# A change to a kernel

A Trainium2 kernel in raw Bass. Each change is traced through the code before it is run; then its result is given, and at the end why.

## The inputs

From the reference program:

~~~python
D_MODEL = 1024
BATCH = 1
SEQ = 256
DEPTH = 2
GRID_W = 64
CTX_LEN = 256
D_MIX = 1024
HEAD_DIM = 64
EPS = 1e-6
A_GROUPS = 4
A_WIDTH = A_GROUPS * HEAD_DIM
CHUNK = 128
B_HEADS = 8
B_KV_HEADS = 2
B_GROUP = B_HEADS // B_KV_HEADS
B_WIDTH = B_HEADS * HEAD_DIM
B_KV_WIDTH = B_KV_HEADS * HEAD_DIM
Q_BLOCK = 128
ATTN_SCALE = HEAD_DIM ** -0.5
ROPE_THETA = 10000.0
HALF_ROT = HEAD_DIM // 2
ROPE_FREQS = HALF_ROT // 2
C_HEADS = 4
C_WIDTH = C_HEADS * HEAD_DIM
M_CHUNK = 128
F_BIAS_LO = 3.0
F_BIAS_HI = 6.0
SPLIT_SIZES = (A_WIDTH, A_WIDTH, A_WIDTH,
               B_WIDTH, B_KV_WIDTH, B_KV_WIDTH, B_WIDTH,
               C_WIDTH, C_WIDTH, C_WIDTH, C_WIDTH, C_WIDTH, 4 * C_HEADS)
D_IN = 3 * A_WIDTH + 2 * B_WIDTH + 2 * B_KV_WIDTH + 5 * C_WIDTH + 4 * C_HEADS
N_MIXERS = 2
N_A_LAYERS = (DEPTH + 1) // 2
N_B_LAYERS = DEPTH // 2
ATTN_SCALE_2 = HEAD_DIM ** -0.5
A_DILATED = ((128, 1), (512, 4), (2048, 16))
A_N_GROUPS = 3
B_HEADS_2 = D_MODEL // HEAD_DIM
def setup_inputs(seed=0):
    out = dict(first_inputs(seed))
    for name, value in second_inputs(seed + 1).items():
        if name != "x":
            out[name + "_2"] = value
    return out
def setup_inputs(seed=0):
    import zlib
    import numpy as np
    out = dict(_drawn_inputs(seed))
    spreads = {}
    factors = {'b_ada': 4.506,
     'g_norm': 5.502,
     'b_s': 8.0,
     'g_q': 8.0,
     'g_k': 8.0,
     'g_head': 8.0,
     'norm_mix_2': 8.0,
     'norm_ffn_2': 4.813,
     'rel_bias_2': 4.696,
     'a_q_norm_2': 8.0,
     'a_k_norm_2': 8.0,
     'b_f_bias_2': 8.0,
     'b_q_norm_2': 8.0,
     'b_k_norm_2': 8.0,
     'router_group_b_2': 7.751,
     'router_expert_b_2': 8.0}
    for name, (base, spread) in spreads.items():
        noise = np.random.default_rng([zlib.crc32(name.encode()), seed]).standard_normal(out[name].shape)
        drawn = base * np.exp(spread * noise) if base else spread * noise
        out[name] = __import__('jax').numpy.asarray(drawn.astype(out[name].dtype))
    for name, factor in factors.items():
        out[name] = (out[name] * factor).astype(out[name].dtype)
    return out
~~~

## The kernel

This version passes the check below. Parts that the changes do not touch are left out, as marked.

~~~python
from contextlib import ExitStack
import numpy as np
import concourse.bass as bass
from concourse import mybir
F32 = mybir.dt.float32
F32R = mybir.dt.float32r
ALU = mybir.AluOpType
ACT = mybir.ActivationFunctionType
AX = mybir.AxisListType
D = 1024
KB = D // 128
T = 4
# ... lines 13 to 29 left out
MOE_UNITS = [(x, t) for x, (s, _) in enumerate(EXPERTS) for t in PLACES[s]]
MOE_ITEMS = [(0, 0), (0, 1)] + [it for x in range(1, N_EXP) for it in ((x, 0), (x, 1), (x - 1, 2))] + [(N_EXP - 1, 2)]
R_HOT, R_G16, R_LOGITS = 72, 192, 256
CHUNKS = [(3072, 3344), (1024, 1536), (512, 1024), (0, 512), (2048, 2560), (2560, 3072), (1536, 2048)]
CTX_LAST = [(3328, 3344), (1280, 1536), None, None, (2304, 2560), (2560, 2816), None]
VC, VCC, VC2, VG, VNM, VNF, VBS = 0, 8, 16, 24, 40, 56, 72
NVA = 80
K_ID, K_J, K_U, K_L, K_MU, K_ML, K_ONE, K_COS, K_SIN, K_W4, K_EPS, K_D1, K_D2, K_D3, K_H, K_SIDES, K_SUM = \
    0, 128, 256, 384, 512, 640, 768, 896, 1024, 1152, 1156, 1157, 1165, 1168, 1192, 1208, 1210
NK = 1230
# ... lines 40 to 47 stand in the diff
SIDE_CHUNK = (6, 5)
# ... lines 49 to 54 stand in the diff
        for half in range(2):
            items.append((kind, layer, lo, hi, half))
    for c in range(4):
        chunk("ada", 0, c * 512, c * 512 + 512)
    chunk("win", 0, *CHUNKS[0])
    for n in range(len(CHUNKS)):
        if n + 1 < len(CHUNKS):
            items.append(("win", 0, *CHUNKS[n + 1], 0))
        for kind, layer, c in MODS_BEHIND[0].get(n, ()):
            chunk(kind, layer, c * 512, c * 512 + 512)
        if n + 1 < len(CHUNKS):
            items.append(("win", 0, *CHUNKS[n + 1], 1))
    for c in MODS_DURING[0]:
# ... lines 68 to 73 stand in the diff
            chunk(kind, layer, c * 512, c * 512 + 512)
    for c in MODS_DURING[1]:
        chunk("ada2", 0, c * 512, c * 512 + 512)
    for n in range(2):
        chunk("wout", 1, n * 512, n * 512 + 512)
    for half in range(2):
        for g in range(3):
            for part in range(3):
                lo = g * 3072 + part * 1024 + half * 512
                chunk("awin", 0, lo, lo + 512)
            chunk("ada2", 1, (6 * half + g) * 512, (6 * half + g) * 512 + 512)
        for c in range(6 * half + 3, 6 * half + 6):
            chunk("ada2", 1, c * 512, c * 512 + 512)
    for half in range(2):
        for n in range(2):
            items.append(("awout", 0, n * 512, n * 512 + 512, half))
    items.append(("moe", 0))
    items.append(("bwf", 0))
    for c in range(6):
        chunk("bwin", 0, c * 512, c * 512 + 512)
    for half in range(2):
        for n in range(2):
            items.append(("bwout", 0, n * 512, n * 512 + 512, half))
    items.append(("moe", 1))
    return items
def build(nc, A, out):
    es = ExitStack()
    with es:
# ... lines 102 to 106 left out
        X = sb("X", T * D).rearrange("p (t d) -> p t d", t=T)
        xt_at = nc.sbuf_base
        assert xt_at == ring_at + 4 * (RING * SLOT + T * D)
        XT = sb("XT", KB * 512).rearrange("p (k n) -> p k n", k=KB)
# ... lines 111 to 127 left out
        GRf = sb("GR", 2 * D)
        GR = GRf.rearrange("p (s d) -> p s d", s=2)
        GF = GR[:, 1, :]
# ... lines 131 to 150 left out
        Ef = sb("E", 2 * 768)
        E = Ef.rearrange("p (a n) -> p a n", a=2)
# ... lines 153 to 160 left out
        WB = [split(f"WB_{i}", 2048, at).rearrange("p (c s n) -> p c s n", c=2, s=2)
              for i, at in enumerate((gr_at, pt_at + 4 * 1024))]
# ... lines 163 to 169 left out
        ps = es.enter_context(nc.psum_tensor("ps", [128, 4096], F32))[:, :]
        hankel = nc.dram_tensor("hankel", [2, 3, 48, HANKEL], F32).ap()
        def bank(b, lo=0, hi=512):
            return ps[:, b * 512 + lo:b * 512 + hi]
# ... lines 174 to 200 left out
        def S(name):
            if name not in sem:
                sem[name] = es.enter_context(nc.semaphore(name))
            return sem[name]
# ... lines 205 to 208 left out
        for name in ("const_in", "rows_in", "rows_late", "x_in", "oh_in", "chain_dve", "chain_act", "pe_freed", "dve_freed",
                     "vec_T", "vec_cols", "silu_e", "silu_done", "ada_sums", "ada_cols", "mods_done",
                     "sq_sum", "xs", "xs_T", "xt_act", "xt_dve", "proj", "evict", "a2d", "d2a", "p2d", "d2p",
                     "p2a", "a2p", "row_scores", "row_max", "row_sum", "row_log", "max_rows", "max_T", "shift_rows", "scores", "probs",
                     "pv", "o_used", "xs_hi", "xs_lo", "w0_hi", "w0_lo", "rounded", "gate_rows", "gate_rows_sb", "yT", "yT_act", "yT_dve", "outp", "out_first", "wo_hi", "wo_lo", "wo_lo_dve", "o_hi", "o_lo", "hk_ps", "hk_sb", "hk_out", "hk_in",
# ... lines 214 to 216 left out
                     "groups", "perm_T", "perm_T_sb", "px", "px_act", "px_dve", "lf_abs", "lf_ln", "lf", "cums", "cums_sb", "x_tile", "gained", "moe_y", "yg", "y_rows", "logits_T", "logits_sb",
# ... lines 218 to 222 left out
            def up(self, name, k=1):
                self.n[name] = self.n.get(name, 0) + k
                return self.n[name]
            def at(self, name):
                return self.n.get(name, 0)
        flat = []
        for it in items:
            flat += [it + item for item in MOE_ITEMS] if it[0] == "moe" else [it]
        index = {}
        for n, it in enumerate(flat):
            index[it] = n
# ... lines 234 to 238 left out
        for n, it in enumerate(flat):
            per_slot[n % RING] += 2 if it[0] == "moe" and it[3] < 2 else 1
            fills.append(per_slot[n % RING])
        def dma_item(sp, n):
# ... lines 243 to 247 left out
            else:
                kind, layer, lo, hi, half = it
                w = A[{"ada": "w_ada", "ada2": "w_ada_2", "win": "w_in", "wout": "w_out", "awin": "a_w_in_2",
# ... lines 251 to 254 left out
        released, units, outs, dve_items, ada_items, mixed = [], 0, 0, 0, 0, 0
        units_at = {}
        for n, it in enumerate(flat):
            kind = it[0]
            if kind == "ada":
                ada_items += 1
                released.append(("ada_used", ada_items))
                continue
            if kind == "ada2":
                dve_items += 1
                released.append(("dve_freed", dve_items))
                continue
            first = len(it) < 5 or it[4] == 0
            if kind == "win":
                if first:
                    units += T if it[1] == 0 or CTX_LAST[CHUNKS.index(it[2:4])] else 2
                    if it[1] == 0:
                        released.append(("win_used", 7 * CHUNKS.index(it[2:4]) + 4))
                        continue
            elif kind in ("awin", "bwin"):
# ... lines 275 to 277 left out
                mixed += 1
                released.append(("b_lo", 4 * mixed))
                continue
            elif kind == "bwf":
                units += 2
            elif kind == "wout":
                if first:
# ... lines 285 to 292 stand in the diff
                    released.append(("out_first", 1 + (kind == "bwout")))
                else:
                    outs += 3 if it[2] == 0 else 1
                    released.append(("outp", outs))
                continue
            else:
                released.append(("w_lo", 48 * it[1] + MOE_ITEMS.index(it[2:4]) + 1))
                continue
            released.append(("proj", units))
        def used(n):
            r = released[n]
            return [(S(name), value) for name, value in (r if isinstance(r, list) else [r])]
        ADA_ORDER = [(0, ch) for ch in range(4)] + [it[1:] for n in range(7) for it in MODS_BEHIND[0].get(n, ())]
        def ada_index(l, ch):
            return ADA_ORDER.index((l, ch))
# ... lines 308 to 313 left out
        def unit_moe(i, x, t):
            return 20 * i + MOE_UNITS.index((x, t)) + 1
# ... lines 316 to 323 left out
        PMT = GR[:, 1, 0:512].rearrange("p (n t j) -> p n t j", n=2, t=2)
# ... lines 325 to 327 left out
        def _(sp):
# ... lines 329 to 341 left out
            def late_rows():
# ... lines 343 to 351 left out
                for a, name in enumerate(("a_q_norm_2", "a_k_norm_2", "b_q_norm_2", "b_k_norm_2")):
# ... lines 353 to 357 left out
            while n < len(flat):
# ... lines 359 to 377 left out
                if part < 2:
                    d4 = slot(n).rearrange("p (k w n) -> p k w n", k=4, w=2)
                    for w, name in enumerate(("w_gate_2", "w_up_2")):
# ... lines 381 to 387 left out
            for t in LAT:
                sp.wait_ge(S("x_tile"), X_MOE[1] - 3 + t)
                sp.dma_start(out[0, (t - 2) * 128:(t - 1) * 128, :], X[:, t, :]).then_inc(S("out_done"), 16)
# ... lines 391 to 397 left out
        O = X[:, 0:2, :].rearrange("p t (k n) -> p (t k) n", n=256)
# ... lines 399 to 410 left out
        def out_block(kind, q):
            k, n = q // 2, q % 2
            it = index[(kind, 0, n * 512, n * 512 + 512, k // 4)]
# ... lines 414 to 424 left out
        def released_block(q):
            ch, k = q // 8, q % 8
            return ("b_used", 7 * ch + k + 1) if k < 7 else ("proj", mixer_units(ch))
        def mixer_units(ch):
            first = "awin" if ch < 18 else "bwin"
            at = [m for m, it in enumerate(flat) if it[0] == first][0]
            return units_at[at] + 2 * (ch if ch < 18 else ch - 18)
        def block_weights(kind, l, chunks, k, n):
            lo = chunks[n][1]
            it = index[(kind, l, lo, lo + 512, k // 4)]
            return slot(it)[:, 512 * (k % 4):512 * (k % 4) + 512], it
        rounded = split("rounded", 400, p_at + 4 * 12672)
        def win_block(q):
            lo, hi = CHUNKS[q // 8]
            w, k = hi - lo, q % 8
            it = index[("win", 0, lo, hi, k // 4)]
            cols = slice((k % 4) * w, (k % 4) * w + w)
            return it, slot(it)[:, cols], WH[:, q % 4, 0:w], WL[:, it % RING, cols]
        def win_block_used(q):
            return ("win_used", 7 * (q // 8) + q % 8 + 1) if q % 8 < 7 else ("proj", T * (q // 8 + 1))
        jrev = rounded[:, 0:128]
        ident_r, causal, both = rounded[:, 0:128], [rounded[:, 128:256], rounded[:, 256:384]], rounded[:, 384:400]
        PB = [Ef[:, 0:1024], PTf[:, 0:1024]]
        SHIFT1 = [split(f"SHIFT1_{n}", 512, p_at + 4 * (2 * n * D_IN + AV)) for n in range(2)]
        PB2 = Ef.rearrange("p (u i n) -> p u i n", u=2, i=2)
# ... lines 450 to 457 left out
        def row_steps(l):
            return [(g, t, a) for g, group in enumerate(GROUPS[l]) for t, a in max_steps(group)]
# ... lines 460 to 466 left out
        def forget_chunks():
            return [(kind, 1024 * a + 512 * h, (FQT[:, 4 * h:4 * h + 4, :], FKT[:, 4 * h:4 * h + 4, :],
                                                 FV[:, :, h, 64:1088].rearrange("p t (h n) -> p t h n", h=8)[:, :, :, 0:64])[a])
                    for a, kind in enumerate("qkv") for h in range(2)]
        def pool_block2(pool):
# ... lines 472 to 477 left out
            pool.wait_ge(S("x_tile"), X_BLOCK1)
# ... lines 479 to 493 left out
            pool.wait_ge(S("x_tile"), X_MOE[0])
# ... lines 495 to 499 left out
        def act_block2(act, c, link, norm, transposed_rows, evict, from_dve, rstd_small, exponentials, row_sums, row_logs, gate_rows_out, s_):
# ... lines 501 to 521 left out
            def qkv(item_kind, chunks, first, gain, beside=None):
# ... lines 523 to 530 left out
                def out(kind, dst, t):
                    if kind == "v":
                        evict(dst[:, t, :], lambda b: b)
                    else:
                        u = c.up("evict") - 1
                        act.wait_ge(S("proj"), u + 1)
                        s_.activation(PTf[:, 512 * t:512 * t + 512], bank(u % 4), ACT.Copy)
                        s_.activation(Ef[:, 512 * t:512 * t + 512], bank(u % 4), ACT.Square).then_inc(S("evict"), 1)
# ... lines 539 to 609 left out
            def moe(i):
                link(s_.activation(warm, eps, ACT.Sqrt))
                act.wait_ge(S("x_tile"), c.up("x_tile"))
# ... lines 613 to 618 left out
                act.wait_ge(S("x_tile"), c.up("x_tile"))
# ... lines 620 to 655 left out
                s_.activation(GR[:, 1, 0:512], bank(2), ACT.Copy).then_inc(S("perm_T_sb"), 1)
# ... lines 657 to 693 left out
        def dve_block2(dve, c, invert_rstd, link, to, tt, ts, from_act, from_pe, ada_ops, ada_cols, pending, mods, norm, row_max, split_max, columns_of, out_proj, v):
# ... lines 695 to 711 left out
            def qkv(item_kind, chunks, first, mod=None, beside={}):
                ops = iter(())
# ... lines 714 to 717 left out
                for n in range(len(chunks) + 1):
                    if before in ("q", "k"):
                        for t in range(2):
                            dve.wait_ge(S("evict"), c.up("evict"))
# ... lines 722 to 731 left out
                    if mod and n % 3 == 2:
                        ops = ada_ops("ada2", 1, mod[n // 3])
# ... lines 734 to 764 left out
            def moe(i):
# ... lines 766 to 855 left out
                def sorted_tokens(half):
                    for k in range(4 * half + 1, 4 * half + 4, 2):
                        dve.wait_ge(S("px"), 8 * i + k + 1)
                        v.tensor_scalar(XT[:, k, 0:256], bank(k, 0, 256), A2[:, i, 1, k:k + 1], M2[:, i, 24 + k:25 + k],
                                        ALU.mult, ALU.add).then_inc(S("px_dve"), 1)
# ... lines 861 to 884 left out
                def gated(place, n):
                    cols = slice(512 * n, 512 * n + 512)
                    tt(YG[:, place, cols], bank(4 + 2 * place + n), GR[:, 0, cols], ALU.mult).then_inc(S("yg"), 1)
# ... lines 888 to 921 left out
                    to("x_tile", ins)
# ... lines 923 to 940 left out
            def dilated_attention(half):
                chunks = range(6 * half + 3, 6 * half + 6)
                ops = (op for ch in chunks for op in ada_ops("ada2", 1, ch))
# ... lines 944 to 989 left out
                dve.wait_ge(S("ada_cols"), c.at("ada") + 3)
# ... lines 991 to 1042 left out
            dve.wait_ge(S("evict"), c.up("evict", 2))
# ... lines 1044 to 1061 left out
        def pe_block2(pe, c, mm, tp, keep_warm, ada, norm_by_tile, unit, project, from_dve, head, max_rows_transposed, row_bank, gate_rows, out_proj, gate_sets):
# ... lines 1063 to 1067 left out
            def qkv(item_kind, chunks, first, x, mod=False, beside={}):
# ... lines 1069 to 1073 left out
                for n in range(len(chunks)):
                    us = [c.up("proj") - 1 for _ in range(2)]
                    pe.wait_ge(S("evict"), us[1] - 3)
                    for k in range(8):
# ... lines 1078 to 1082 left out
                        for t in range(2):
                            ins = passes(bank(us[t] % 4), lambda s: tokens[n][t][:, s, k],
                                         lambda s: b[:, s], k == 0, k == 7)
                            if k == 7:
                                ins.then_inc(S("proj"), 1)
# ... lines 1088 to 1104 left out
                pe.wait_ge(S("evict"), c.at("proj"))
                pe.wait_ge(S("a2p"), c.at("a2p"))
            def out_part(kind, g_col, pairs_ready):
# ... lines 1108 to 1125 left out
                for u, t, n in us:
                    products(u, t, n, range(4, 8)).then_inc(S("outp"), 1)
            def moe(i):
                complete = c.up("x_tile", 2)
# ... lines 1130 to 1134 left out
                pe.wait_ge(S("x_tile"), complete - 1)
                transposes(2, range(4, KB))
                mm(bank(7, 64, 84), ones, C_E[i], start=True, stop=True)
                pe.wait_ge(S("x_tile"), complete)
# ... lines 1139 to 1283 left out
            def dilated_attention(half):
# ... lines 1285 to 1307 left out
                def scores_of(u):
# ... lines 1309 to 1312 left out
                    blocks = ((0, 256, 0, 0), (256, 384, 1, 128)) if g == 0 else ((0, 128, 0, 0), (128, 256, 1, 128))
# ... lines 1314 to 1492 left out
        def _(pool):
# ... lines 1494 to 1520 left out
            for l in range(2):
                tiles = slice(0, T) if l == 0 else slice(2, T)
                for half, w in enumerate((CQ, CV)):
                    pool.wait_ge(S("bz_tanh"), 2 * l + half + 1)
                    e, x = P[:, tiles, w:w + 256], P[:, tiles, BZ + 256 * half:BZ + 256 * half + 256]
                    nc.gpsimd.tensor_scalar(e, e, 0.5, 0.5, ALU.mult, ALU.add).then_inc(S("chain_pool"), 1)
# ... lines 1527 to 1537 left out
        def _(act):
            c = Count()
            s_ = nc.scalar
            def link(ins):
                ins.then_inc(S("chain_act"), 1)
                act.wait_ge(S("chain_act"), c.up("chain_act"))
# ... lines 1544 to 1580 left out
            def normalized_rows(tiles):
                roots_ready()
                for t in tiles:
                    act.wait_ge(S("x_tile"), c.up("x_tile"))
# ... lines 1585 to 1590 left out
            def twice_normalized_rows():
                roots_ready()
                for t in LAT:
                    y = XS[:, t - 2, :]
                    act.wait_ge(S("x_tile"), c.up("x_tile"))
                    s_.activation(XS[:, t, :], X[:, t, :], ACT.Square, accum_out=ss[:, t:t + 1]).then_inc(S("a2d"), 1)
# ... lines 1597 to 1636 left out
            def evict(dst, src):
                u = c.up("evict") - 1
                act.wait_ge(S("proj"), u + 1)
                s_.activation(dst, src(bank(u % 4)), ACT.Copy).then_inc(S("evict"), 1)
# ... lines 1641 to 1713 left out
            def block1(l):
# ... lines 1715 to 1735 left out
                act.wait_ge(S("evict"), c.at("evict"))
# ... lines 1737 to 1761 left out
        def _(dve):
            c = Count()
            v = nc.vector
            def link(ins):
                ins.then_inc(S("chain_dve"), 1)
                dve.wait_ge(S("chain_dve"), c.up("chain_dve"))
            def to(name, ins):
                ins.then_inc(S(name), 1)
                dve.wait_ge(S(name), c.up(name))
            def tt(out_, a, b, op):
                return v.tensor_tensor(out_, a, b, op)
# ... lines 1773 to 1793 left out
            pending = []
            def ada_ops(kind, l, ch):
                a_ = c.up("ada_dve")
                assert kind == "ada2"
                sides = ((0, 16),)
                for half in range(2):
                    n = index[(kind, l, ch * 512, ch * 512 + 512, half)]
                    item_ready(dve, n)
                    w = slot(n).rearrange("p (k n) -> p k n", k=4)
                    for kk in range(4):
                        k = half * 4 + kk
                        for s, col in sides:
                            o, sc = acc[:, a_ % 2, a_ // 2 % 2, :], silu_c[:, col + k:col + k + 1]
                            if k == 0:
                                ins = v.tensor_scalar(o, w[:, kk, :], sc, None, ALU.mult)
                            else:
                                ins = v.scalar_tensor_tensor(o, w[:, kk, :], sc, o, ALU.mult, ALU.add)
                            if (kk, s) != (3, len(sides) - 1):
                                link(ins)
                                yield
                    to("dve_freed", ins)
                    yield
            def ada(kind, l, ch):
                for _ in ada_ops(kind, l, ch):
                    pass
                ada_cols()
                a = c.up("ada") - 1
                pending.append((kind, l, ch, a, bank(6 + a % 2, 0, 8)))
            def ada_cols():
                if pending:
                    kind, l, ch, a, b = pending.pop()
                    dve.wait_ge(S("ada_cols"), a + 1)
                    src = b.rearrange("p (s j) -> p s j", s=2)
                    if kind == "ada":
                        link(tt(M1[:, l, :, 4 * ch:4 * ch + 4], src,
                                rows(VB[:, l * 24 + 4 * ch:l * 24 + 4 * ch + 4], 2), ALU.add))
                    else:
                        link(tt(M2[:, l, 4 * ch:4 * ch + 4], src[:, 0, :],
                                VD[:, l * 48 + 4 * ch:l * 48 + 4 * ch + 4], ALU.add))
# ... lines 1833 to 1842 left out
            def mods(kind, l):
# ... lines 1844 to 1850 left out
                else:
                    for s, (at, col) in enumerate(((VNM, 8), (VNF, 32))):
                        ins = v.scalar_tensor_tensor(A2[:, l, s, :], M2[:, l, col:col + 8], 1.0,
                                                     VA[:, at + 8 * l:at + 8 * l + 8], ALU.add, ALU.mult)
# ... lines 1855 to 1857 left out
            def invert_rstd(tiles):
                r_ = rstd[:, tiles[0]:tiles[-1] + 1]
                from_act()
                to("d2a", v.reciprocal(r_, r_))
# ... lines 1862 to 1864 left out
            def transposed_block(k, tiles, scale, shift, dst=None):
                dve.wait_ge(S("xs_T"), c.up("xs_T", 2))
                for s in ((0, 1) if len(tiles) == 4 else (0,)):
                    lo, hi = (256, 512) if s == 0 else (0, 256)
                    ins = v.tensor_scalar(XT[:, k, lo:hi] if dst is None else dst[:, k, :], bank(k, lo, hi), scale(s)[:, k:k + 1],
                                          shift(s)[:, k:k + 1], ALU.mult, ALU.add)
# ... lines 1871 to 1893 left out
            def gelu_part(tiles):
                n = len(tiles)
                x = P[:, tiles[0]:tiles[0] + n, 0:512]
                e = Ef[:, 0:n * 512].rearrange("p (t n) -> p t n", t=n)
# ... lines 1898 to 1903 left out
            def qk_norm(l):
                for t in range(T):
                    h0 = 0 if (l == 0 or t >= 2) else 8
                    x = P[:, t, BQ + 64 * h0:BV]
                    e = Ef[:, 64 * h0:640]
                    link(tt(e, x, x, ALU.mult))
                    link(v.reduce_sum(hs[:, 10 * t + h0:10 * t + 10], e.rearrange("p (h d) -> p h d", d=HD), AX.X))
# ... lines 1911 to 1913 left out
                for t in range(T):
# ... lines 1915 to 1921 left out
                    if t >= 2:
                        cos = K[:, K_COS + 64 * (t - 2):K_COS + 64 * (t - 1)]
                        sin = K[:, K_SIN + 64 * (t - 2):K_SIN + 64 * (t - 1)]
                        e1 = Ef[:, 0:640].rearrange("p (h d) -> p h d", d=HD)
# ... lines 1926 to 1931 left out
                        link(tt(x, e1, PTf[:, 0:640].rearrange("p (h d) -> p h d", d=HD), ALU.add))
# ... lines 1933 to 1936 left out
            def gates(l):
                g = gtmp.rearrange("p (t n) -> p t n", t=T)
                link(tt(g, P[:, :, CG:CG + 16], rows(BG[:, l, :], T), ALU.add))
# ... lines 1940 to 1948 left out
            def layer_norm_v(L):
# ... lines 1950 to 1952 left out
                for t in range(n):
                    link(v.reduce_sum(m[:, t], x[:, t], AX.X))
                link(ts(lnm[:, 0:4 * n], lnm[:, 0:4 * n], 1.0 / HD))
                for t in range(n):
                    link(tt(x[:, t], x[:, t], bc(m[:, t], HD), ALU.subtract))
                    e = Ef[:, 0:256].rearrange("p (g d) -> p g d", g=4)
                    link(tt(e, x[:, t], x[:, t], ALU.mult))
                    ins = v.reduce_sum(s[:, t], e, AX.X)
# ... lines 1961 to 1967 left out
            def post(l, ci, L):
                if ci == 0:
                    gates(l)
                    silu_part(CZ, CZ + 256, L, Ef)
                elif ci == 2:
                    qk_norm(l)
                elif ci == 3:
                    silu_part(AZ, AZ + 256, L, Ef)
# ... lines 1976 to 1979 left out
                elif ci == 5:
# ... lines 1981 to 1984 left out
                    silu_part(CO, CO + 256, L, Ef, sigmoid=True)
            def row_max(o, bank_, x):
# ... lines 1987 to 1989 left out
                for n, src in enumerate(parts):
                    ins = v.tensor_reduce(o[n], src, AX.X, ALU.max, negate=True)
# ... lines 1992 to 2000 left out
            def columns_of(kind, l, ch, b):
                pending.append((kind, l, ch, c.up("ada") - 1, b))
                ada_cols()
            def attention_block1(l, gate_exponents):
                groups, chunks, steps = GROUPS[l], MODS_DURING[l], row_steps(l)
                ops = (op for ch in chunks for op in ada_ops("ada2", 0, ch))
# ... lines 2007 to 2035 left out
                for g, (_, blocks, _) in enumerate(groups):
                    for kb in range(blocks):
                        if 8 + u < len(steps):
                            step(8 + u)
                        next(ops, None)
                        if u == 4 and len(steps) > 8:
                            columns_of("ada2", 0, chunks[0], bank(5, 0, 8))
# ... lines 2043 to 2052 left out
                        next(ops, None)
                        u += 1
                c.up("scores", u)
                finals(len(groups) - 1)
                for _ in ops:
                    pass
                for ch in chunks[done:]:
# ... lines 2060 to 2076 stand in the diff
                    dve.wait_ge(S("gf_in"), 16)
                to("gained", tt(y, X[:, t, :], GF, ALU.mult))
                from_act()
                to("d2a", ts(NM[:, t:t + 1], ss[:, t:t + 1], EPS / D, EPS * EPS))
                from_act()
                to("d2a", v.reciprocal(rstd[:, t:t + 1], rstd[:, t:t + 1]))
                from_act()
                link(v.reciprocal(rstd[:, t - 2:t - 1], rstd[:, t - 2:t - 1]))
                link(ts(X[:, t, :], y, rstd[:, t - 2:t - 1]))
            def block1(l):
                def sums_and_gated_values(L):
# ... lines 2088 to 2093 left out
                    to("d2p", v.tensor_copy(Ef[:, 0:512], bank(5)))
                    from_pe()
                    to("d2p", v.reduce_max(zmax, bank(4, 64, 192)[0:32, :], AX.X))
                    from_pe()
                    for g in range(4):
                        src = ps[:, 2560 + 64 * n * g:2560 + 64 * n * (g + 1)].rearrange("p (t d) -> p t d", t=n)
                        u = P[:, L[0]:L[0] + n, AU + 64 * g:AU + 64 * g + 64]
                        link(v.scalar_tensor_tensor(u, src, VA[:, VBS + 4 * l + g:VBS + 4 * l + g + 1], u,
                                                    ALU.add, ALU.mult))
# ... lines 2103 to 2112 left out
                for k, (lo, hi) in enumerate(CHUNKS):
                    for kind, layer, ch in MODS_BEHIND[l].get(k, ()) if l == 1 else ():
                        ada(kind, layer, ch)
                    units = 4 if (l == 0 or CTX_LAST[k]) else 2
                    if k == 6 and l == 1:
                        ada_cols()
                        to("d2p", v.memset(gtmp[:, 0:1], 0.0))
                    before = [[it[1:] for it in MODS_BEHIND[0].get(k - n, ())] if l == 0 else [] for n in (1, 2)]
                    for it in before[0]:
                        ada_copy(*it)
                    dve.wait_ge(S("evict"), c.up("evict", units))
                    if before[1]:
                        ada_sums(3 + k, before[1])
                    if k == 6 and l == 0:
                        mods("ada", 1)
# ... lines 2128 to 2138 left out
                for q in range(8):
                    if q % 4 >= 2 or l == 0:
# ... lines 2141 to 2143 left out
                        to("d2p", tt(z4, src, rows(mask[q // 4], 4), ALU.add))
                        link(v.reduce_max(MX[:, 4 * q:4 * q + 4], z4, AX.X))
                def gate_exponents():
# ... lines 2147 to 2149 left out
                    for j in range(4):
                        link(tt(t3[:, :, j, :], m3[:, :, j, :], z3[:, :, j, :], ALU.max))
                        link(tt(m3[:, :, j + 1, :], t3[:, :, j, :], b3[:, :, j, :], ALU.add))
# ... lines 2153 to 2158 left out
                    link(tt(expm, BB[:, 0:32], MT, ALU.add))
# ... lines 2160 to 2162 left out
                if l == 1:
                    mods("ada2", 0)
# ... lines 2165 to 2189 left out
                c.up("evict", 14)
# ... lines 2191 to 2193 left out
            def head_sums(l, tiles):
                x3 = P[:, 0 if l == 0 else 2:T, CQ:CK]
                for t in tiles:
# ... lines 2197 to 2199 left out
                    link(v.reduce_sum(hs[:, 4 * t:4 * t + 4], e, AX.X))
            def states(l):
# ... lines 2202 to 2207 left out
                for j in (1, 2):
                    link(tt(STATES[j + 1], STATES[j], bc(decay2[:, j - 1], 65), ALU.mult))
                    ins = tt(STATES[j + 1], STATES[j + 1], products_of_keys(j), ALU.add)
# ... lines 2211 to 2213 left out
            def mlstm(l):
# ... lines 2215 to 2229 left out
                def normalized(n):
# ... lines 2231 to 2235 left out
                    to("num_used", tt(e, e, num, ALU.add) if j else v.tensor_copy(e, num))
# ... lines 2237 to 2243 left out
                    else:
                        link(tt(e[:, :, 0:64], e[:, :, 0:64], bc(dn, 64), ALU.mult))
                        link(tt(h, h, e[:, :, 0:64], ALU.add))
# ... lines 2247 to 2265 left out
            invert_rstd(range(T))
# ... lines 2267 to 2270 left out
            mods("ada", 0)
            block1(0)
            block1(1)
            dve_block2(dve, c, invert_rstd, link, to, tt, ts, from_act, from_pe, ada_ops, ada_cols, pending, mods, norm, row_max, split_max, columns_of, out_proj, v)
        @block.tensor
        def _(pe):
# ... lines 2277 to 2290 left out
            def ada(sides, to=None):
                a, n = c.up("ada") - 1, c.up("ada_dve")
                pe.wait_ge(S("dve_freed"), 2 * n)
                to = bank(6 + a % 2, 0, 8) if to is None else to
                for s in range(sides):
                    for j in range(4):
                        ins = mm(to[:, 4 * s + j:4 * s + j + 1], acc[:, n % 2, n // 2 % 2, 128 * j:128 * j + 128],
                                 ones[:, 0:1], start=True, stop=True)
                ins.then_inc(S("ada_cols"), 1)
            def ada_rows(l, ch):
                a = ada_index(l, ch)
                for half in range(2):
                    n = index[("ada", l, 512 * ch, 512 * ch + 512, half)]
# ... lines 2304 to 2320 left out
            def norm(tiles, blocks=range(KB)):
                for k in blocks:
# ... lines 2323 to 2332 left out
            def norm_by_tile(tiles, before_sum=0, before_last=0, before_chunks=0):
                complete = c.up("x_tile", len(tiles))
                last = 128 * tiles[-1]
                def warm_blocks(blocks):
                    for k in blocks:
                        keep_warm(1, k, 128, last)
                def transposes(t, blocks):
                    for k in blocks:
# ... lines 2341 to 2347 left out
                pe.wait_ge(S("x_tile"), complete)
# ... lines 2349 to 2358 left out
            def unit(fill):
                u = c.up("proj") - 1
                if u >= 4:
                    pe.wait_ge(S("evict"), u - 3)
                fill(bank(u % 4)).then_inc(S("proj"), 1)
            def project(b, t, its, lo, hi, width, kk=4, lhs=lambda kb, t: XT[:, kb, 128 * t:128 * t + 128], blocks=range(KB)):
                for half, n in enumerate(its):
                    item_ready(pe, n)
                    w = slot(n)[:, 0:kk * width].rearrange("p (k n) -> p k n", k=kk)
                    for k in range(kk):
                        if half * kk + k not in blocks:
                            continue
                        ins = mm(b[:, 0:hi - lo], lhs(half * kk + k, t), w[:, k, lo:hi],
                                 start=(half == 0 and k == 0), stop=(half == len(its) - 1 and k == kk - 1))
                return ins
            def project_split(n, behind):
                w = CHUNKS[n][1] - CHUNKS[n][0]
                us = [c.up("proj") - 1 for _ in range(T)]
                for k in range(KB):
# ... lines 2378 to 2382 left out
                    for t in range(T):
                        if k == 0 and us[t] >= 4:
                            pe.wait_ge(S("evict"), us[t] - 3)
# ... lines 2386 to 2389 left out
                        if k == KB - 1:
                            ins.then_inc(S("proj"), 1)
                    if k < KB - 1:
                        ins.then_inc(S("win_used"), 1)
                    if n == SIDE_CHUNK[0] and k in (1, 3, 5):
                        behind[k // 2]()
# ... lines 2396 to 2412 left out
            def attention_block1(l):
                groups, chunks = GROUPS[l], MODS_DURING[l]
                units = [(g, kb) for g, (_, blocks, _) in enumerate(groups) for kb in range(blocks)]
                steps = row_steps(l)
                def step(n):
                    g, t, a = steps[n]
                    t0, blocks, kv = groups[g]
                    b = row_bank(n, 8, True)
                    for t in (0, 1) if t is None else (t,):
                        for i in range(2):
                            o = bank(b + i) if blocks == 4 else bank(b + i, 256 * t, 256 * t + 256)
                            ins = mm(o, QT[head(i), 2 * kv + a, 128 * (t0 + t):128 * (t0 + t) + 128],
                                     KT[head(i), kv, 0:128 * blocks], start=True, stop=True)
# ... lines 2426 to 2438 left out
                def values(u):
                    g, kb = units[u]
                    _, blocks, kv = groups[g]
# ... lines 2442 to 2444 left out
                    for i in range(2):
                        ins = mm(bank(4)[head(i), :], P[:, kb, BV + 64 * kv:BV + 64 * kv + 64], PB[u % 2][:, 512 * i:512 * i + 512],
                                 start=(kb == 0), stop=(kb == blocks - 1))
# ... lines 2448 to 2459 left out
                for u, (g, kb) in enumerate(units):
# ... lines 2461 to 2468 left out
                    if u == 4 and len(steps) > 8:
                        ada(1, bank(5, 0, 8))
# ... lines 2471 to 2477 left out
                for _ in chunks[1 if len(steps) > 8 else 0:]:
                    ada(1)
            def gate_rows(cols):
                for s, col in enumerate(cols):
                    for k in range(KB):
                        ins = mm(ps[:, 2048 + 1024 * s + 128 * k:2048 + 1024 * s + 128 * k + 128],
                                 col[:, k:k + 1].to_broadcast([128, 128]), ident, start=True, stop=True)
# ... lines 2485 to 2505 stand in the diff
                units, done = mlstm_units(l), 8 * l
                def tile_and_rows(n):
                    j, d = units[n]
                    t = tile_of(j, d)
                    return slice(128 * t, 128 * t + 128), t, 4 * d + j, d, j
                def queries_by_keys(n):
# ... lines 2512 to 2559 left out
                        numerators(n - 2)
                if l == 0:
                    keep_warm(1, 4)
            def block1(l):
                L = list(range(T)) if l == 0 else list(LAT)
                n = len(L)
                pe.wait_ge(S("mods_done"), l + 1)
                if l == 0:
                    norm(range(T), range(6, KB))
                else:
                    norm_by_tile(range(T), before_last=5, before_chunks=3)
                def sums_and_groups():
                    from_dve()
                    for d in range(2):
                        mm(bank(4, 16 * d, 16 * d + 16), tri[d], LF[:, 16 * d:16 * d + 16], start=True, stop=True)
                    mm(bank(4, 32, 64), ones, LF, start=True, stop=True).then_inc(S("p2d"), 1)
                    for g in range(4):
                        ins = tp(bank(5, 128 * g, 128 * g + 128), WS[:, l, g, :])
                    ins.then_inc(S("p2d"), 1)
                def columns_and_mixed_values():
                    from_dve(2)
                    tp(bank(4, 64, 192)[0:32, :], Z).then_inc(S("p2d"), 1)
                    for g in range(4):
                        ins = mm(ps[:, 2560 + 64 * n * g:2560 + 64 * n * (g + 1)].rearrange("p (t d) -> p t d", t=n),
                                 Ef[:, 128 * g:128 * g + 128], P[:, L[0]:L[0] + n, AV + 64 * g:AV + 64 * g + 64],
# ... lines 2585 to 2590 left out
                behind = (sums_and_groups, columns_and_mixed_values, largest)
                for k, (lo, hi) in enumerate(CHUNKS):
                    its = [index[("win", l, lo, hi, h)] for h in range(2)]
                    if l == 0:
                        project_split(k, behind)
                    for t in range(T) if l == 1 else ():
                        r = (lo, hi) if (l == 0 or t >= 2) else CTX_LAST[k]
                        if r:
                            unit(lambda b: project(b, t, its, r[0] - lo, r[1] - lo, hi - lo))
                        if k == SIDE_CHUNK[1] and t >= 1:
                            behind[t - 1]()
                    if l == 0:
                        if k > 1:
# ... lines 2604 to 2612 stand in the diff
                        from_dve()
                    for h in range(4):
                        ins = mm(bank((4, 7)[q % 2], 128 * h, 128 * h + 128),
                                 Z[:, 4 * q + h:4 * q + h + 1].to_broadcast([128, 128]), ident, start=True, stop=True)
                    ins.then_inc(S("p2d"), 1)
                z_rows = list(enumerate(q for q in range(8) if q % 4 >= 2 or l == 0))
# ... lines 2619 to 2636 left out
                if l == 0:
                    pe.wait_ge(S("evict"), c.at("proj"))
                    keep_warm(1, 0)
                from_dve(2)
                pe.wait_ge(S("evict"), c.at("proj"))
# ... lines 2642 to 2680 left out
            pe_block2(pe, c, mm, tp, keep_warm, ada, norm_by_tile, unit, project, from_dve, head, max_rows_transposed, row_bank, gate_rows, out_proj, gate_sets)
def constants():
# ... lines 2683 to 2694 left out
        for half, at in ((0, s // 64), (1, s % 64)):
# ... lines 2696 to 2708 left out
    for i in (0, 64):
        for j in range(8):
            k[i + j, K_D1 + j] = k[i + 8 + j, K_D1 + j] = 1
        for block, t in enumerate((0, 1, 1)):
# ... lines 2713 to 2716 left out
    for g, (window, dil) in enumerate(DILATION):
# ... lines 2718 to 2740 left out
~~~

## The check

Each version is built for the chip and then run in the instruction-level simulator with its race detector on. The run must end, and the outputs must be finite and agree with the reference within bounds. A version can fail by a data race, a semaphore race, a deadlock, NaN or inf, wrong values, a read of memory that it has not written, or a refusal by the build. The simulator fills memory that was never written with NaN and refuses most reads of bytes that still belong to an earlier tile.

## Change 1, to the kernel above

~~~diff
--- before.py
+++ after.py
@@ -40,8 +40,9 @@
 HANKEL = 384
 DILATION = ((128, 1), (512, 4), (2048, 16))
 MODS_BEHIND = ({0: (('ada', 0, 4), ('ada', 0, 5)), 1: (('ada', 1, 0),), 2: (('ada', 1, 1), ('ada', 1, 2)), 3: (('ada', 1, 3),), 4: (('ada', 1, 4), ('ada', 1, 5))},
-               {0: (('ada2', 0, 3),), 1: (('ada2', 0, 4),), 2: (('ada2', 0, 5),), 3: (('ada2', 0, 6),), 4: (('ada2', 0, 7),), 5: (('ada2', 0, 8),), 6: (('ada2', 0, 9),)})
+               {n: (('ada2', 0, 5 + n),) for n in range(5)})
 MODS_DURING = ((0, 1, 2), (10, 11))
+MODS_OUT = (3, 4)
 GROUPS = ([(2, 4, 0), (2, 4, 1), (0, 2, 0), (0, 2, 1)], [(2, 4, 0), (2, 4, 1)])
 UNITS_BLOCK1 = 20
 OUTPUTS_BLOCK1 = 6
@@ -49,6 +50,8 @@
 def max_steps(group):
     t0, blocks, _ = group
     return [(t, a) for t in range(2) for a in range(2)] if blocks == 4 else [(None, a) for a in range(2)]
+def output_order(tiles):
+    return [(t, n) for n in range(2) for t in tiles] if len(tiles) == T else [(t, n) for t in tiles for n in range(2)]
 def ring_items():
     items = []
     def chunk(kind, layer, lo, hi):
@@ -68,6 +71,8 @@
         chunk("ada2", 0, c * 512, c * 512 + 512)
     for n in range(2):
         chunk("wout", 0, n * 512, n * 512 + 512)
+    for c in MODS_OUT:
+        chunk("ada2", 0, c * 512, c * 512 + 512)
     for n, (lo, hi) in enumerate(CHUNKS):
         chunk("win", 1, lo, hi)
         for kind, layer, c in MODS_BEHIND[1].get(n, ()):
@@ -285,8 +290,7 @@
                     if it[2] == 0:
                         units += 14
                     outs += T if it[1] == 0 else 2
-                tiles = T if it[1] == 0 else 2
-                released.append(("outp", outs + tiles - 1 if it[2] == 0 else outs))
+                released.append(("outp", outs + 1 if it[1:3] == (1, 0) else outs))
                 continue
             elif kind in ("awout", "bwout"):
                 if first:
@@ -2060,17 +2064,28 @@
                     columns_of("ada2", 0, ch, bank(6 + c.at("ada") % 2, 0, 8))
             def out_proj(tiles, side, behind=None):
                 dve.wait_ge(S("gate_rows_sb"), c.up("gate_rows_sb", len(set(side(t) for t in tiles))))
-                for t in tiles:
-                    for n in range(2):
-                        u = c.up("outp") - 1
-                        dve.wait_ge(S("outp"), u + 1)
-                        x = X[:, t, n * 512:n * 512 + 512]
-                        to("outp_used", tt(Ef[:, 0:512], bank((u + 2) % 4), GR[:, side(t), n * 512:n * 512 + 512], ALU.mult))
-                        ins = tt(x, x, Ef[:, 0:512], ALU.add)
-                        if n == 0:
-                            link(ins)
-                    to("x_tile", ins)
-                    (behind or (lambda t: invert_rstd([t])))(t)
+                ops = (ada_ops("ada2", 0, ch) for ch in MODS_OUT)
+                for i, (t, n) in enumerate(output_order(tiles)):
+                    if len(tiles) == T:
+                        if i in (0, 5):
+                            chunk_ops = next(ops)
+                        if i < 4 or i > 4:
+                            for _ in range(2 if i < 4 else 3):
+                                next(chunk_ops, None)
+                        if i in (3, 7):
+                            ada_cols()
+                            a = c.up("ada") - 1
+                            pending.append(("ada2", 0, MODS_OUT[i // 4], a, bank(6 + a % 2, 0, 8)))
+                    u = c.up("outp") - 1
+                    dve.wait_ge(S("outp"), u + 1)
+                    x = X[:, t, n * 512:n * 512 + 512]
+                    to("outp_used", tt(Ef[:, 0:512], bank((u + 2) % 4), GR[:, side(t), n * 512:n * 512 + 512], ALU.mult))
+                    ins = tt(x, x, Ef[:, 0:512], ALU.add)
+                    if n == 0:
+                        link(ins)
+                    else:
+                        to("x_tile", ins)
+                        (behind or (lambda t: invert_rstd([t])))(t)
             def twice_inverted(t):
                 y = XS[:, t - 2, :]
                 if t == LAT[0]:
@@ -2485,21 +2500,22 @@
                     ins.then_inc(S("gate_rows"), 1)
             def out_proj(kind, l, tiles, lhs, last_blocks=None):
                 pe.wait_ge(S("evict"), c.at("proj"))
-                for t in tiles:
-                    for n in range(2):
-                        its = [index[(kind, l, n * 512, n * 512 + 512, h)] for h in range(2)]
-                        u = c.up("outp") - 1
-                        if u - outp0[0] >= 4:
-                            pe.wait_ge(S("outp_used"), u - 3)
-                        b = bank((u + 2) % 4)
-                        if last_blocks and u == outp0[0]:
-                            project(b, t, its, 0, 512, 512, lhs=lhs, blocks=range(6))
-                            last_blocks()
-                            pe.wait_ge(S("evict"), c.at("proj"))
-                            ins = project(b, t, its, 0, 512, 512, lhs=lhs, blocks=range(6, 8))
-                        else:
-                            ins = project(b, t, its, 0, 512, 512, lhs=lhs)
-                        ins.then_inc(S("outp"), 1)
+                for i, (t, n) in enumerate(output_order(tiles)):
+                    its = [index[(kind, l, n * 512, n * 512 + 512, h)] for h in range(2)]
+                    u = c.up("outp") - 1
+                    if u - outp0[0] >= 4:
+                        pe.wait_ge(S("outp_used"), u - 3)
+                    b = bank((u + 2) % 4)
+                    if last_blocks and u == outp0[0]:
+                        project(b, t, its, 0, 512, 512, lhs=lhs, blocks=range(6))
+                        last_blocks()
+                        pe.wait_ge(S("evict"), c.at("proj"))
+                        ins = project(b, t, its, 0, 512, 512, lhs=lhs, blocks=range(6, 8))
+                    else:
+                        ins = project(b, t, its, 0, 512, 512, lhs=lhs)
+                    ins.then_inc(S("outp"), 1)
+                    if len(tiles) == T and i in (4, 7):
+                        ada(1)
                 outp0[0] = c.at("outp")
             outp0, gate_sets = [0], [0]
             def mlstm(l):
@@ -2604,9 +2620,7 @@
                             ada_row_cols([it[1:] for it in MODS_BEHIND[0][k - 2]])
                         for it in MODS_BEHIND[0].get(k, ()):
                             ada_rows(*it[1:])
-                    if l == 1 and k > 0:
-                        ada(1)
-                    if l == 1 and k == 6:
+                    if l == 1 and k - 1 in MODS_BEHIND[1]:
                         ada(1)
                 def rows_of_z(n_, q):
                     if n_ >= 2:
~~~

### Trace

1. Hunks in order.
   - `MODS_BEHIND[1]` becomes keys 0..4 for chunks 5..9. `MODS_OUT = (3, 4)` is new.
   - `output_order` is new: n is outer for four tiles, t is outer otherwise.
   - `ring_items`: chunks 3 and 4 of ada2 stand behind wout of layer 0.
   - `released`: wout counts on `outp`.
   - DVE `out_proj`: new order, ada2 arithmetic on `acc`, `pending`, PSUM banks 6 and 7, semaphores `dve_freed` and `ada_cols`.
   - PE `out_proj`: new order, `ada(1)` after i = 4 and i = 7.
   - PE `block1`: `ada(1)` only where `k - 1 in MODS_BEHIND[1]`.

2. Does the ada2 order agree everywhere? The ring has 0,1,2, then wout, then 3,4, then 5..9 behind win chunks 0..4, then 10,11. DVE consumes 0,1,2 in attention, 3,4 in `out_proj`, and 5..9 in the loop over CHUNKS. PE's `ada(1)` runs twice in `out_proj`, then at k = 1..5, five times. The old code ran it at k = 1..6 plus once more, seven times. Two moved and five stayed, so the counts agree.

3. Releases. At layer 0, n = 0 is used by units 1..4 and n = 1 by units 5..8, so the releases are 4 and 8. At layer 1 `outs` is 10 at n = 0; the units are (2,0),(2,1),(3,0),(3,1) = 9..12, and the last use of n = 0 is 11 = `outs + 1`. n = 1 gives 12. These are right.

4. Can the ring lock up? RING is left out, but the old order needed all four wout items resident before it released any (n = 0 only at 7), so RING is at least 4. Let w be the first wout item. With RING = 4, chunk 3 (w+4, w+5) needs `outp` 4. PE reaches that without any `outp_used`, since only units with `u - outp0[0] >= 4` wait for it. Chunk 4 (w+6, w+7) needs `outp` 8. DVE first wants it at i = 5, after five `outp_used`, while PE's eighth unit needs four. A larger RING asks for less. This closes.

5. The generator. `ada_ops` yields 4 times per half, 8 per chunk. For i = 0..3, 2 each makes 8, so both `dve_freed` increments for chunk 3 are issued. For i = 5, 6, 7, 3 each makes 9 calls; the ninth ends it through `next(..., None)`. The object made at i = 0 serves until `next(ops)` at i = 5. PE's `ada(1)` behind i = 4 waits for `dve_freed` of chunk 3, which DVE gives at i = 3 after only three outputs. PE's second waits for chunk 4, given at DVE's i = 7 before the wait for the eighth `outp`. DVE's `ada_cols()` at i = 7 waits for PE's first `ada(1)`, issued before units i = 5..7. There is no cycle.

6. Banks while `out_proj` runs. Outputs use banks 0..3 by `bank((u + 2) % 4)`. `ada` writes `bank(6 + a % 2, 0, 8)`. `gate_rows` for two sides fills columns 2048 onward (banks 4,5) and 3072 onward (banks 6,7). Could `ada` overwrite the gate rows? DVE first waits `gate_rows_sb` for both sides, only then issues chunk 3's arithmetic, and PE waits for that through `dve_freed`. So the copy out of banks 6 and 7 is finished. This closes.

7. X and residual order. `(t, 0)` ends in `link(ins)`; `(t, 1)` ends in `to("x_tile", ins)`. Each tile raises `x_tile` once, at i = 4..7, after both halves. Ef is rewritten only after `link` or `to` has waited for its reader. `invert_rstd` follows each tile as before.

8. Who reads chunk 3? At i = 3 DVE calls `ada_cols()` and appends chunk 3. At i = 7 `ada_cols()` pops it, waits for its increment, and copies its four columns of PSUM into M2. Between PE's writing at i = 4 and this read, PE issues units 5..7 in banks 0..3, then `ada(1)` for chunk 4 in the bank of other parity. Chunk 3 survives.

9. Who reads chunk 4, and what happens to its bank first? At i = 7 DVE executes `pending.append(("ada2", 0, MODS_OUT[i // 4], a, bank(6 + a % 2, 0, 8)))`. `out_proj` then does `tt`, `x_tile` and `invert_rstd`, with no `ada_cols()`. The next printed `ada_cols()` is inside `ada(kind, layer, ch)` for chunk 5, at k = 0 of `block1(1)`, after that layer's norm.

10. The norm of block1(1) on PE is `norm_by_tile(range(T), before_last=5, before_chunks=3)`. Its printed consumer on DVE is `transposed_block`: with four tiles it reads `bank(k, 256, 512)` for s = 0 and `bank(k, 0, 256)` for s = 1, for its block k, and the norm's blocks run up to 7. So the norm's transposes fill columns 0..255 of both bank 6 and bank 7. Chunk 4's result is columns 0..3 of one of those, whichever parity `a` has.

11. Is there an order that saves it? PE issues `ada(1)` for chunk 4, then the transposes, and the Trainium skill's TensorE page says matmuls complete in program order. The sums are therefore written first and the transposes replace them. DVE's norm waits `xs_T` before reading blocks, and only afterwards does chunk 5's `ada` pop chunk 4. Its wait `ada_cols >= a + 1` was met long before, so it does not block; it reads transposed row data in place of the sums.

12. Would a left-out line flush `pending`? The lines of DVE's norm and those before the chunk loop are not printed. In the earlier version `columns_of` appended and popped at once, and `out_proj` left nothing pending, so no printed line called for a flush there. A flush after the last `x_tile` would need an order against the tile 0 transposes into blocks 6 and 7. No printed wait of PE gives one.

13. Does the late read count as a race? It comes after `xs_T`, which the transposes into that bank raise. The next `ada` into the same parity (chunk 6) waits for `dve_freed` raised after the read. So the late read is ordered against PE's transposes and PE's next `ada` in that bank, and the contents are wrong. The transposed rows are finite.

14. Effect: `tt(M2[:, l, 4 * ch:4 * ch + 4], src[:, 0, :], VD..., ALU.add)` with ch = 4 sets M2 columns 16..19 of ada2 layer 0 from normalized X data. Those are half of one of the six modulation vectors of a block-2 layer, between the shift/scale set (0..15) and the FFN set (24..39, with `M2[:, i, 24 + k]` the FFN shift). The position is that of the mixer's gate, which multiplies the residual branch, so the output moves well past a rounding bound.

15. The rest: at k = 6, l = 1, `ada_cols()` pops chunk 9 and then raises `d2p`; chunk 9's PE sums were issued at k = 5. `acc` rotates over four buffers and its reader is waited for by then.

16. Weighing: ring, releases, counts and gate-row banks hold. The one fault is chunk 4's sums left in bank 6 or 7 across the norm's transposes. On the printed lines it happens on every schedule, with the late read ordered against PE's accesses and finite data. The forecast is wrong values, with a data race as the alternative if a hidden flush reads beside the transposes.

Verdict before the run: it gives wrong values (chance of passing: 17 in 100).

### Result

The version failed with a data race.

~~~text
PsumBankConflict: PSUM bank conflict (core 0): PE WRITE(ps) and the earlier DVE READ(ps) both use PSUM bank 7, partitions 0-31, and nothing orders them: the earlier instruction is DVE instruction #376 and engine PE is only synchronized with DVE instructions through #375.
Prior Instruction I-4392 : DVE TensorTensor wait:S[ada_cols]>=4 out=[dt.float32@M2_set+12:[[96, 128], [1, 4]]] in=[dt.float32@ps_set+3584:[[4096, 128], [1, 4]], dt.float32@VD_set+12:[[96, 128], [1, 4]]] op=AluOpType.add  update:S[chain_dve]++1
Current Instruction I-8689 :  PE Matmult out=[dt.float32@ps_set+3584:[[4096, 128], [1, 128]]] in=[dt.float32@K_set:[[1230, 128], [1, 128]], dt.float32@P_set+896:[[13376, 128], [1, 128]]] start_tensor_calc=True stop_tensor_calc=True is_transpose=True tile_size=(128, 128) tile_position=(0, 0) 
~~~

## Trying a fix

The message names a fault that no step of the trace found. DVE #376 adds `VD` columns 12..15 to `ps` column 3584: chunk 3's sums, a = 3, bank 7. It is the `ada_cols()` at i = 7, after the last `dve_freed` of chunk 4. PE's second `ada(1)` waits only for that increment, matching "through #375". PE then leaves `out_proj`, and the transpose I-8689 into bank 7 belongs to `norm_by_tile`; tile 0's rows are ready from i = 4 on. The change moved the read here with no wait behind it. Chunk 4's sums in bank 6 have the same slip and are also popped too late, as steps 9 to 11 found. A repair must read both before the norm and hold PE until then. The eighth `outp_used` follows the i = 7 reads on DVE, so it can carry that order without a new semaphore.

~~~diff
--- before.py
+++ after.py
@@ -2077,4 +2077,6 @@
                             a = c.up("ada") - 1
                             pending.append(("ada2", 0, MODS_OUT[i // 4], a, bank(6 + a % 2, 0, 8)))
+                            if i == 7:
+                                ada_cols()
                     u = c.up("outp") - 1
                     dve.wait_ge(S("outp"), u + 1)
@@ -2517,4 +2519,6 @@
                     if len(tiles) == T and i in (4, 7):
                         ada(1)
+                if len(tiles) == T:
+                    pe.wait_ge(S("outp_used"), c.at("outp"))
                 outp0[0] = c.at("outp")
             outp0, gate_sets = [0], [0]
~~~

DVE reads chunks 3 and 4 and waits for each add before it raises the eighth `outp_used`; PE waits for 8 before any transpose of the norm. No cycle shows: PE's eighth unit needs `outp_used` 4, its second `ada(1)` needs `dve_freed` given before DVE's new wait, and only then does PE wait for 8. The counts of `ada` stay equal. The risk is a second fault in left-out lines, such as a buffer sharing bytes with `acc`. Chance of passing: 85 in 100.

The patched version passed the check.

The run confirms that both copies now stand before PE's reuse of banks 6 and 7; the patched version was not run on a chip. The patch cures the fault. It gives up overlap: PE's norm waits for DVE's eighth multiply, and DVE waits at i = 7 for chunk 4's sums. The try states as fact that I-8689 belongs to `norm_by_tile`, whose transposes are left out. No run tested chunk 4's earlier copy alone.

## Why change 1 failed

The deciding rule, in the Trainium skill's PSUM page, is that two engines' accesses to one bank and quadrant must be ordered, reads included. Before the change no `ada` sums were pending in `out_proj`. In `block1(1)` the next `ada(1)` on the same parity waited for a `dve_freed` given after the copy, and `d2p` followed the last copy. A chip can be harmed: overlap raises `PSUM_COLLISION` with wrong reads, and an early transpose replaces the sums.

The trace in hindsight. Step 8 went wrong: "Chunk 3 survives." It checked only units 5..7 and the second `ada(1)`, assuming PE did nothing more in bank 7 before DVE's i = 7 copy ended. Step 5 already had `dve_freed` given at i = 7, and step 10 had the transposes filling bank 7. Joining these gives the race. Step 13 tested only chunk 4's late read for ordering, so the ranking in step 16 missed the earlier fault.

Steps 9 to 11 named a second fault: chunk 4 left in `pending` across the norm, in bank 6 (a = 4). It is likely real in the failing version, but no run reached it and some DVE norm lines are unprinted. The patched version lacks it: chunk 4 is appended and popped at i = 7, ahead of the eighth `outp_used` that PE waits for.

To carry over. When PSUM results are copied out later than before, compare each copy with the waits that stand before the writing engine's next use of that bank. One of them must count an increment given after the copy, directly or through another engine. A release given just before the copy does not cover it.
